# A change to a kernel

A Trainium2 kernel in raw Bass. Each change is traced through the code before it is run; then its result is given, and at the end why.

## The inputs

From the reference program:

~~~python
D_MODEL = 1024
BATCH = 1
SEQ = 256
DEPTH = 1
CHUNK = 64
D_MIX = D_MODEL
CONV_WIDTH = D_MIX // 2
CONV_GROUPS = 8
CONV_K = 3
HGRN_WIDTH = D_MIX - CONV_WIDTH
HGRN_HEADS = 4
HGRN_DK = HGRN_WIDTH // HGRN_HEADS
HGRN_DV = HGRN_WIDTH // HGRN_HEADS
N_PROJ_SLOTS = 7
PROJ_WIDTH = 3 * CONV_WIDTH + 4 * HGRN_WIDTH
MEM_LEN = 256
XATTN_HEADS = 4
XATTN_HEAD_DIM = D_MODEL // XATTN_HEADS
N_GROUPS = 4
EXPERTS_PER_GROUP = 4
N_EXPERTS = N_GROUPS * EXPERTS_PER_GROUP
TOPK_IN_GROUP = 2
D_EXPERT = D_MODEL // 2
EPS = 1e-6
DEPTH_2 = 2
GRID_W = 64
CTX_LEN = 256
HEAD_DIM = 64
ROPE_BASE = 10000.0
NEG_INF = -1e30
Q_BLOCK = 128
NA_HEADS = 8
NA_WIN_R = 8
NA_WIN_C = 16
NA_QCB = 16
NA_KCB = 32
NA_WIDTH = NA_HEADS * HEAD_DIM
NA_SCALE = HEAD_DIM ** -0.5
MLA_HEADS = 8
MLA_Q_LORA = 384
MLA_KV_LORA = 256
MLA_NOPE = 64
MLA_ROPE = 32
MLA_V = 64
MLA_QK = MLA_NOPE + MLA_ROPE
MLA_WIDTH = MLA_HEADS * MLA_V
MLA_SCALE = MLA_QK ** -0.5
DIFF_HEADS = 4
DIFF_D = 64
DIFF_V = 2 * DIFF_D
def setup_inputs(seed=0):
    out = dict(first_inputs(seed))
    for name, value in second_inputs(seed + 1).items():
        if name != "x":
            out[name + "_2"] = value
    return out
def setup_inputs(seed=0):
    import zlib
    import numpy as np
    out = dict(_drawn_inputs(seed))
    spreads = {}
    factors = {'hgrn_norm': 3.447,
     'xattn_norm': 8.0,
     'mem_norm': 8.0,
     'b_group': 8.0,
     'b_expert': 8.0,
     'final_norm': 2.722,
     'norm_g_2': 2.725,
     'na_rpb_2': 8.0,
     'na_q_g_2': 8.0,
     'na_k_g_2': 8.0,
     'mla_cq_g_2': 8.0,
     'mla_ckv_g_2': 7.041,
     'mla_q_g_2': 8.0,
     'mla_k_g_2': 8.0,
     'diff_q_g_2': 8.0,
     'diff_k_g_2': 8.0,
     'diff_lk1_2': 5.16,
     'diff_lq2_2': 8.0,
     'diff_lk2_2': 3.119,
     'diff_subln_g_2': 3.832}
    for name, (base, spread) in spreads.items():
        noise = np.random.default_rng([zlib.crc32(name.encode()), seed]).standard_normal(out[name].shape)
        drawn = base * np.exp(spread * noise) if base else spread * noise
        out[name] = __import__('jax').numpy.asarray(drawn.astype(out[name].dtype))
    for name, factor in factors.items():
        out[name] = (out[name] * factor).astype(out[name].dtype)
    return out
~~~

## The kernel

This version passes the check below. Parts that the changes do not touch are left out, as marked.

~~~python
from contextlib import ExitStack
import math
import concourse.bass as bass
from concourse import mybir
F32 = mybir.dt.float32
F32R = mybir.dt.float32r
U32 = mybir.dt.uint32
ALU = mybir.AluOpType
ACT = mybir.ActivationFunctionType
X_AXIS = mybir.AxisListType.X
P = 128
D = 1024
# ... lines 13 to 17 left out
SLOT = KT_D * 512
RING = 4
# ... lines 20 to 26 left out
LAYERS = 2
UNITS = 8
# ... lines 29 to 33 left out
BRANCHES = ["na", "mla", "diff"]
# ... lines 35 to 62 left out
        self.sem, self.name, self.count, self.book = sem, name, 0, book
    def step(self, *key):
        self.count += 1
        self.book["now"][(self.name, key)] = self.count
        return 1
    def at(self, *key):
        return self.book["before"].get((self.name, key), 1) if self.book["before"] is not None else 1
# ... lines 70 to 72 left out
def weight_chunks(w):
    def cols(ap, c0, n):
        return ap[:, c0:c0 + n].rearrange("(k p) n -> p k n", p=P)
    before, after = [], []
    for part in [4, 3, 5, 6, 1, 2, 0]:
        before.append((("mix", part), cols(w["w_in"][0], 512 * part, 512), ("mix", part, 1)))
    for half in range(2):
        before.append((("mixout", half), cols(w["w_out"][0], 512 * half, 512), ("mixout", half, TT - 1)))
    for n in range(2):
        before.append((("xk", n), cols(w["w_kv"][0], 512 * n, 512), ("xk", n, 1)))
    for n in range(2):
        before.append((("xv", n), cols(w["w_kv"][0], D + 512 * n, 512), ("xv", n, TT - 1)))
    for n in range(2):
        before.append((("xq", n), cols(w["w_q"][0], 512 * n, 512), ("xq", n, 1)))
    for n in range(2):
        before.append((("xo", n), cols(w["w_o"][0], 512 * n, 512), ("xo", n, TT - 1)))
    for l in range(LAYERS):
        win = w["w_in_2"][l]
        def add(key, src, *last):
            after.append((key, src, last))
        def add_split(key, c0, n, *last, of=win):
            src = cols(of, c0, n)
            after.append(((*key, "s0"), src[:, 0:KT_S, :], ("first", *key)))
            after.append(((*key, "s1"), src[:, KT_S:KT_D, :], last))
        def add_conditioning(l, numbers):
            for n in numbers:
                add(("ada", l, n), cols(w["w_ada_2"][l], 512 * n, 512), "ada", l, n)
        if l == 0:
            add_conditioning(l, range(4))
        for b, branch in enumerate(BRANCHES):
            if branch == "mla":
# ... lines 104 to 106 left out
                add(("mla", l, "ukv"), cols(w["w_ukv_2"][l], 0, 1024), "mla", l, "ukv", 3, 1)
                add(("mla", l, "uq"), cols(w["w_uq_2"][l], 0, 768), "mla", l, "uq", 3, 1)
            else:
                for part, c0 in zip("kvq", (C_NAK, C_NAV, C_NAQ) if branch == "na" else (C_DK, C_DV, C_DQ)):
                    add_split((branch, l, part), c0, 512, branch, l, part, 3)
                add_split(("z", l, b), C_Z + 512 * b, 512, "z", l, b, 3)
            if branch == "diff" and l + 1 < LAYERS:
# ... lines 114 to 121 stand in the diff
    return before, after
def tiles_of(l, what):
    return [0, 1, 2, 3] if l < LAYERS - 1 or what == "kv" else [2, 3]
def attention_units(l):
    return [(t, u) for t in tiles_of(l, "q") for u in range(UNITS)]
def load_program(sp, k):
    w = k.w
    before, after = weight_chunks(w)
    def load(n, chunks, ring):
        key, src, _ = chunks[n]
# ... lines 132 to 134 left out
        dst = k.pool6[:, slot * SLOT:slot * SLOT + src.shape[1] * src.shape[2]]
        k.loads[slot] += 1
        k.landed[key] = (slot, 16 * k.loads[slot])
        k.chunk_floats[key] = src.shape[1] * src.shape[2]
        sp.dma_start(dst.rearrange("p (k n) -> p k n", k=src.shape[1]), src).then_inc(k.slot_loaded[slot], 16)
# ... lines 140 to 161 left out
    for slot in range(MOE_RING):
# ... lines 163 to 165 left out
        else:
            sp.wait_ge(k.scores_done.sem, k.scores_done.at("x", TT - 1, HEADS1 - 1))
# ... lines 168 to 201 left out
    def load_bias(l):
        for t in range(TT):
            for r in range(2):
                for h in range(8):
                    at = w["rpb"][l, h, 7 - 2 * t - r, 0:1]
                    src = bass.AP(tensor=at.tensor, offset=at.offset, ap=[[1, 64], [127, 4], [1, 64]])
                    dst = k.bias[64 * r:64 * r + 64, t, h, :].rearrange("p (a b) -> p a b", a=4)
                    sp.dma_start(dst, src).then_inc(k.bias_loaded, 16)
# ... lines 210 to 212 left out
    for n in range(len(after)):
        key = after[n][0]
        if key == ("out", 0, 1, "s0"):
            sp.wait_ge(k.merged.sem, k.merged.at(0, 2, 1, 3))
            load_layer_vectors(1)
            load_bias(1)
# ... lines 219 to 224 stand in the diff
    sp.wait_ge(k.stored, 16)
def tensor_program(pe, k):
    readers = {}
    def wait(signal, *key):
        pe.wait_ge(signal.sem, signal.at(*key))
    def use(bank, signal, *key):
        if bank in readers:
# ... lines 232 to 234 left out
    def weights(key, kt, cols):
        slot, value = k.landed[key]
        pe.wait_ge(k.slot_loaded[slot], value)
        return k.pool6[:, slot * SLOT:slot * SLOT + kt * cols].rearrange("p (k n) -> p k n", k=kt)
    def split_weights(key, cols):
        if key[0] in ("na", "diff") and key[2:] in (("v", "s1"), ("q", "s0"), ("q", "s1")) or key[0] == "z" and key[2] != 1:
# ... lines 241 to 243 left out
        slot, _ = k.landed[key]
        parts = (k.split_ring[:, slot, HALF:HALF + KT_S * cols], k.split_ring[:, slot, 0:KT_S * cols])
# ... lines 246 to 250 left out
    def gemm_split(key, cols, groups, middle=None, between=None, ready=None, lhs=None):
        left_hi, left_lo = lhs or (k.h_hi, k.h_lo)
        banks = {}
        for part in range(2):
            w_hi, w_lo = split_weights((*key, "s%d" % part), cols)
            for step, tile, reader in groups:
# ... lines 257 to 260 left out
                for c in range(KT_S):
                    kt = KT_S * part + c
                    h_hi, h_lo = left_hi[:, kt, P * tile:P * tile + P], left_lo[:, kt, P * tile:P * tile + P]
                    out = banks[tile][:, 0:cols]
# ... lines 265 to 279 left out
    def gemm_rows(key, kt, cols, lhs, groups, out_cols=None):
        wt = weights(key, kt, cols)
        for step, tile, c0, n, reader in groups:
# ... lines 283 to 298 left out
    def transposes(step, blocks, reader, width=P):
        flip[0] += 1
        bank = k.bank_of[step] = use("T%d" % (flip[0] % 2), *reader)
# ... lines 302 to 306 left out
        for half in range(2):
# ... lines 308 to 314 left out
    bank = use("T0", k.cols_ready)
    for n in range(2):
        mm = nc.tensor.transpose(bank[:, P * n:P * n + P], k.col_rows[:, n, :], k.ident)
    mm.then_inc(k.turned.sem, k.turned.step("cols"))
# ... lines 319 to 321 left out
    def level_scores(n):
# ... lines 323 to 327 left out
        if size == 128:
# ... lines 329 to 332 left out
            mm.then_inc(k.scores_done.sem, k.scores_done.step("level", n, 0))
            return
        for half in range(2):
# ... lines 336 to 340 left out
            mm.then_inc(k.scores_done.sem, k.scores_done.step("level", n, half))
# ... lines 342 to 353 left out
        bank = use("O%d" % t, k.hgrn_out, t)
# ... lines 355 to 366 left out
    for half in range(2):
# ... lines 368 to 384 left out
    def cross_scores(n):
        t, h = units[n]
        bank = k.bank_of["x", t, h] = use("S%d" % (n % 2), k.probs_ready, "x", t, h)
# ... lines 388 to 390 left out
        mm.then_inc(k.scores_done.sem, k.scores_done.step("x", t, h))
# ... lines 392 to 396 left out
        bank = k.bank_of["xo_bank", t, h] = use("O%d" % (n % 2), k.cross_out, t, h)
# ... lines 398 to 416 left out
    bank = k.bank_of["router",] = gemm_bank(k.routed)
# ... lines 418 to 423 left out
    bank = k.bank_of["places",] = gemm_bank(k.places_read)
# ... lines 425 to 430 left out
    for bank in sorted(readers):
# ... lines 432 to 453 left out
        for part, bank, sem, freed in ((0, gate_bank, k.pair_gate, k.pair_silu), (1, up_bank, k.pair_up, k.pair_hidden)):
# ... lines 455 to 476 left out
        for half in range(2):
# ... lines 478 to 498 left out
        for part, (sem, freed) in enumerate([(k.moe_gate, k.moe_silu), (k.moe_up, k.moe_hidden)]):
# ... lines 500 to 542 left out
        bank = k.bank_of["ada", l, n] = gemm_bank(k.ada_rows_ready, l, n)
# ... lines 544 to 556 left out
    for l in range(LAYERS):
        for t in range(4):
            turn_normed(("h", l), t)
        def project(branch, part, kind, cols=512):
# ... lines 561 to 570 left out
        def attention(branch):
            dim, vd = QK_DIM[branch], V_DIM[branch]
            todo = attention_units(l)
            def scores(n):
# ... lines 575 to 584 left out
                mm.then_inc(k.scores_done.sem, k.scores_done.step(branch, l, t, u))
# ... lines 586 to 601 left out
            for n in range(len(todo) + 1):
# ... lines 603 to 608 left out
                if branch == "diff" and l + 1 < LAYERS:
# ... lines 610 to 613 left out
        for b, branch in enumerate(BRANCHES):
            def gate_product():
                gemm_split(("z", l, b), 512, [(("z", l, b, t), t, (k.z_read, l, b, t)) for t in tiles_of(l, "q")])
            if branch == "mla":
                project("mla", "ckv", "kv", cols=288)
                project("mla", "cq", "q", cols=384)
                gate_product()
                for part, kind, n in (("ckv", "kv", 2), ("cq", "q", 3)):
                    for t in tiles_of(l, kind):
                        wait(k.latent_normed, l, part, t)
                        src = k.ckv_rows if part == "ckv" else k.cq_rows
                        transposes((part, l, t), [src[:, t, P * c:P * c + P] for c in range(n)], (k.latent_turned, l, part, t))
                wait(k.latent_turned, l, "cq", 3)
                gemm_rows(("mla", l, "ukv"), 2, 1024, lambda c, t: k.ckvt[:, c, P * t:P * t + P],
                          [(("mla", l, "ukv", t, half), t, 512 * half, 512, (k.proj_read, "mla", l, "ukv", t, half))
                           for t in tiles_of(l, "kv") for half in range(2)])
# ... lines 630 to 632 left out
            for t in tiles_of(l, "kv"):
                turn_heads(branch, "k", t)
            if branch == "mla":
                gemm_rows(("mla", l, "uq"), 3, 768, lambda c, t: k.cqt[:, c, P * t:P * t + P],
                          [(("mla", l, "uq", t, half), t, 384 * half, 384, (k.proj_read, "mla", l, "uq", t, half))
                           for t in tiles_of(l, "q") for half in range(2)])
# ... lines 639 to 641 left out
            for t in tiles_of(l, "q"):
# ... lines 643 to 645 left out
            def turn_branch():
                for t in tiles_of(l, "q"):
                    wait(k.branch_gated, l, b, t)
                    transposes(("o", l, b, t), [k.o[:, t, P * c:P * c + P] for c in range(4)], (k.branch_turned, l, b, t))
# ... lines 650 to 659 stand in the diff
                           middle=turn_branch if half == 0 else None, between=branch_product)
        for t in tiles_of(l, "q"):
            for half in range(2):
# ... lines 663 to 672 left out
        for half in range(2):
            gemm_split(("out", l, half), 512,
                       [(("out", l, half, t), t, (k.layer_done, "x", l, t, half)) for t in tiles_of(l, "q")],
                       ready=(lambda t: (k.y_split, l, t, 1)) if half == 0 else None, lhs=(k.y_hi, k.y_lo))
def scalar_program(act, k):
    nc = k.nc
    def wait(signal, *key):
        act.wait_ge(signal.sem, signal.at(*key))
    def activate(out, in_, func, **more):
        return nc.scalar.activation(out, in_, func, **more)
    wait(k.cols_ready)
    for n, name in enumerate(["c_2", "c_ctx_2"]):
        ins = activate(k.sc[:, :, n], k.cols[:, COLS[name]:COLS[name] + 8], ACT.Silu)
    ins.then_inc(k.silu_c.sem, k.silu_c.step())
    wait(k.lb_diff)
    activate(k.lb, k.lb_raw, ACT.Sigmoid).then_inc(k.lb_ready.sem, k.lb_ready.step())
    for pair in range(2):
        wait(k.gemm_done, "mix", 4, pair)
        at = slice(512 * pair, 512 * pair + 512)
        bank = k.bank_of["mix", 4, pair]
        activate(k.lf[:, at], bank, ACT.Sigmoid)
        activate(k.kk[:, at], bank, ACT.Sigmoid, scale=-1.0).then_inc(k.mix_read.sem, k.mix_read.step(4, pair))
    for pair in range(2):
        wait(k.gemm_done, "mix", 3, pair)
        activate(k.qq[:, 512 * pair:512 * pair + 512], k.bank_of["mix", 3, pair], ACT.Copy)\
            .then_inc(k.mix_read.sem, k.mix_read.step(3, pair))
    wait(k.f_ready)
    activate(k.lf, k.lf, ACT.Ln).then_inc(k.logf_ready.sem, k.logf_ready.step())
    for t in range(TT):
        wait(k.gemm_done, "mix", 5, t)
        activate(k.v[:, t, :], k.bank_of["mix", 5, t], ACT.Copy).then_inc(k.mix_read.sem, k.mix_read.step(5, t))
    def level_exp(n):
# ... lines 705 to 707 left out
        activate(k.level_e, k.level_d, ACT.Exp).then_inc(k.level_exp.sem, k.level_exp.step(n))
    for part, dst, func in [(6, k.silu_g, ACT.Silu), (1, k.cc, ACT.Copy)]:
# ... lines 710 to 712 left out
        for pair in range(2):
            wait(k.gemm_done, "mix", part, pair)
            activate(dst[:, 512 * pair:512 * pair + 512], k.bank_of["mix", part, pair], func)\
# ... lines 716 to 736 left out
    def cross_exp(n):
# ... lines 738 to 741 left out
        activate(k.probs[:, n % 2, 0:TOK], k.bank_of["x", t, h][:, 0:TOK], ACT.Exp, bias=k.nmax[:, n % 4:n % 4 + 1],
                 accum_out=k.psums[:, n % 4:n % 4 + 1]).then_inc(k.probs_ready.sem, k.probs_ready.step("x", t, h))
    cross_exp(0)
    for n, (t, h) in enumerate(units):
# ... lines 746 to 750 left out
        activate(k.probs_t[:, n % 2, 0:TOK], k.bank_of["xp", t, h][:, 0:TOK], ACT.Copy)\
            .then_inc(k.probs_turned.sem, k.probs_turned.step("x", t, h))
        wait(k.pv_done, "x", t, h)
        activate(k.t_out[:, 2 * h:2 * h + 2, P * t:P * t + P],
# ... lines 755 to 757 left out
    activate(k.route_ge, k.route_ge, ACT.Exp).then_inc(k.route_exp.sem, k.route_exp.step("group"))
    wait(k.route_diff, "expert")
    activate(k.route_ee, k.route_ee, ACT.Exp).then_inc(k.route_exp.sem, k.route_exp.step("expert"))
    def expert(e, first):
        for pair in range(2):
# ... lines 763 to 765 left out
            activate(k.moe_g[:, pair, :], k.all_banks[pair], ACT.Silu).then_inc(k.moe_silu, 1)
    def weights_out(p):
        act.wait_ge(k.pair_turned, p + 1)
        activate(k.weighted_t, k.all_banks[4][:, 0:TOK], ACT.Copy).then_inc(k.pair_weights, 1)
    def expert_pair(p, first, last):
# ... lines 771 to 773 left out
        activate(k.pair_g, k.all_banks[0], ACT.Silu).then_inc(k.pair_silu, 1)
        act.wait_ge(k.pair_h_turned, p + 1)
        activate(k.pair_ht, k.all_banks[6].rearrange("p (c n) -> p c n", c=4), ACT.Copy).then_inc(k.pair_h_ready, 1)
        act.wait_ge(k.pair_down, p + 1)
        for half in range(2):
            activate(k.down_rows[:, 512 * half:512 * half + 512], k.all_banks[2 + half], ACT.Copy).then_inc(k.pair_rows, 1)
# ... lines 780 to 788 left out
    with act.Else():
        expert(0, True)
        expert(1, False)
        with act.Fori(1, N_EXPERTS // 2) as i:
# ... lines 793 to 800 stand in the diff
                wait(k.turned, "ada t", min(l + 1, LAYERS - 1), n - 2)
            elif n >= 2:
                wait(k.turned, "ada t", l, n - 2)
            elif l > 0:
                wait(k.turned, "ada t", l - 1, n + 2)
            activate(k.ada_rows[:, n % 2, :], k.bank_of["ada", l, n], ACT.Copy)\
                .then_inc(k.ada_rows_ready.sem, k.ada_rows_ready.step(l, n))
        def high_parts(*keys):
            for key in keys:
                slot, value = k.landed[key]
                act.wait_ge(k.slot_loaded[slot], value)
                n = k.chunk_floats[key]
                activate(k.split_ring[:, slot, HALF:HALF + n], k.pool6[:, slot * SLOT:slot * SLOT + n], ACT.Copy)\
                    .then_inc(k.weights_high.sem, k.weights_high.step(*key))
        halves = lambda *key: [(*key, "s0"), (*key, "s1")]
        next_halves = {"na": [*halves("mla", l, "ckv"), ("mla", l, "cq", "s0")],
                       "mla": [*halves("diff", l, "k"), ("diff", l, "v", "s0")]}
        if l == 0:
# ... lines 819 to 824 stand in the diff
                .then_inc(k.h_high.sem, k.h_high.step(l, t))
        high_parts(("na", l, "v", "s0"))
        def middle_high(n, tiles, *keys):
            if n == len(tiles) // 2 - 1:
                high_parts(*keys)
        def project(branch, part, kind, *ahead):
            for n, t in enumerate(tiles_of(l, kind)):
                wait(k.gemm_done, branch, l, part, t)
                bank = k.bank_of[branch, l, part, t]
                if part == "v":
                    dst, src = k.v[:, t, :], bank
                elif part == "ckv":
                    dst, src = k.ckv_rows[:, t, :], bank[:, 0:288]
                elif part == "cq":
                    dst, src = k.cq_rows[:, t, :], bank[:, 0:384]
                else:
                    dst, src = k.head_rows[:, t, 0:512], bank
                    if part == "q" and t in tiles_of(l, "kv"):
                        wait(k.turned, branch, l, "k", t, 1)
                activate(dst, src, ACT.Copy).then_inc(k.proj_read.sem, k.proj_read.step(branch, l, part, t))
                middle_high(n, tiles_of(l, kind), *ahead)
        def gate(b):
            if b > 0:
                wait(k.merged, l, b - 1, 1, 3)
            for t in tiles_of(l, "q"):
                wait(k.gemm_done, "z", l, b, t)
                activate(k.sz[b][:, t, :], k.bank_of["z", l, b, t], ACT.Silu).then_inc(k.z_read.sem, k.z_read.step(l, b, t))
        def turn_heads(branch, part, t):
            dim = QK_DIM[branch]
            dst = k.qt if part == "q" else k.kt
            for g in range(2):
                wait(k.turned, branch, l, part, t, g)
                activate(dst[0:dim, 4 * g:4 * g + 4, P * t:P * t + P],
# ... lines 858 to 860 left out
        for b, branch in enumerate(BRANCHES):
            if branch == "mla":
                project("mla", "ckv", "kv", ("mla", l, "cq", "s1"))
                high_parts(("z", l, b, "s0"))
                project("mla", "cq", "q", ("z", l, b, "s1"))
                gate(b)
                for t in tiles_of(l, "kv"):
                    for half in range(2):
                        wait(k.gemm_done, "mla", l, "ukv", t, half)
                        bank = k.bank_of["mla", l, "ukv", t, half].rearrange("p (h d) -> p h d", h=4)
                        activate(k.head_rows[:, t, 384 * half:384 * half + 384].rearrange("p (h d) -> p h d", h=4)[:, :, 0:64],
                                 bank[:, :, 0:64], ACT.Copy)
                        activate(k.v[:, t, 256 * half:256 * half + 256].rearrange("p (h d) -> p h d", h=4),
                                 bank[:, :, 64:128], ACT.Copy)\
                            .then_inc(k.proj_read.sem, k.proj_read.step("mla", l, "ukv", t, half))
            else:
                project(branch, "k", "kv", (branch, l, "v", "s1"))
                high_parts((branch, l, "q", "s0"))
                project(branch, "v", "kv", (branch, l, "q", "s1"))
            for t in tiles_of(l, "kv"):
                turn_heads(branch, "k", t)
            if branch == "mla":
                for t in tiles_of(l, "q"):
                    for half in range(2):
                        wait(k.gemm_done, "mla", l, "uq", t, half)
                        activate(k.head_rows[:, t, 384 * half:384 * half + 384],
                                 k.bank_of["mla", l, "uq", t, half][:, 0:384], ACT.Copy)\
                            .then_inc(k.proj_read.sem, k.proj_read.step("mla", l, "uq", t, half))
            else:
                high_parts(("z", l, b, "s0"))
                project(branch, "q", "q", ("z", l, b, "s1"))
                gate(b)
            for t in tiles_of(l, "q"):
                turn_heads(branch, "q", t)
            todo = attention_units(l)
            def exp(n):
# ... lines 897 to 901 left out
                activate(k.probs[:, n % 2, 0:keys], k.bank_of[branch, l, t, u][:, 0:keys], ACT.Exp,
                         bias=k.nmax[:, n % 4:n % 4 + 1], accum_out=k.psums[:, n % 4:n % 4 + 1])\
                    .then_inc(k.probs_ready.sem, k.probs_ready.step(branch, l, t, u))
            def turned_probs(n):
                t, u = todo[n]
                keys = 512 if t >= 2 else TOK
                wait(k.turned, "p", branch, l, t, u)
                if n >= 2:
# ... lines 910 to 916 stand in the diff
                    exp(n)
                if n >= 1:
                    turned_probs(n - 1)
# ... lines 920 to 927 stand in the diff
                    .then_inc(k.branch_turned.sem, k.branch_turned.step(l, b, t))
            steps = [(half, t) for half in range(2) for t in tiles_of(l, "q")]
            for n, (half, t) in enumerate(steps):
                wait(k.gemm_done, "gm", l, b, half, t)
                if n >= 2:
                    wait(k.merged, l, b, *steps[n - 2])
# ... lines 934 to 942 stand in the diff
                high_parts(*next_halves[branch][1:])
        for t in tiles_of(l, "q"):
            for half in range(2):
                wait(k.turned, "y", l, t, half)
                activate(k.y_hi[:, 4 * half:4 * half + 4, P * t:P * t + P],
# ... lines 948 to 951 left out
        high_parts(*halves("out", l, 0), *halves("out", l, 1))
def vector_program(dve, k):
    nc = k.nc
    v = nc.vector
    def wait(signal, *key):
        dve.wait_ge(signal.sem, signal.at(*key))
# ... lines 958 to 961 left out
    def rstd(sums, n, *key):
        v.tensor_scalar(sums, sums, 1.0 / n, EPS, ALU.mult, ALU.add).then_inc(k.mean_squares.sem, k.mean_squares.step(*key))
        wait(k.rstd_ready, *key)
    def norm(what, tile, src):
        slot = tile % 2
        if slot in xn_reader:
            wait(k.turned, *xn_reader[slot])
        xn_reader[slot] = (what, tile, 1)
        then(v.tensor_tensor_reduce(out=k.xn[:, slot, :], in0=src, in1=src, scale=1.0, scalar=0.0, op0=ALU.mult,
                                    op1=ALU.add, accum_out=k.ss[:, 0:1]))
        rstd(k.ss[:, 0:1], D, what, tile)
        v.tensor_scalar(k.xn[:, slot, :], src, k.ss[:, 0:1], None, ALU.mult)\
            .then_inc(k.norm_rows.sem, k.norm_rows.step(what, tile))
        wait(k.norm_rows, what, tile)
    def ht_out(what, tile, at, gain, shift=None):
        for half in range(2):
# ... lines 978 to 981 left out
            src = k.bank_of[what, tile, half].rearrange("p (c t) -> p c t", c=4)
            ins = v.tensor_tensor(dst, src, gain[:, 4 * half:4 * half + 4].unsqueeze(2).to_broadcast([P, 4, P]), ALU.mult)
            if shift is not None:
                then(ins)
                ins = v.tensor_tensor(dst, dst, shift[:, 4 * half:4 * half + 4].unsqueeze(2).to_broadcast([P, 4, P]), ALU.add)
            ins.then_inc(k.ht_ready.sem, k.ht_ready.step(what, tile, half))
    def col(name, at, n):
        return k.cols[:, COLS[name] + at:COLS[name] + at + n]
    def group_norm(x3, groups, dim, scratch, *key):
        sq = scratch[:, 0:groups * dim].rearrange("p (g d) -> p g d", g=groups)
        then(v.tensor_tensor(sq, x3, x3, ALU.mult))
        then(v.tensor_reduce(k.ss[:, 0:groups], sq, X_AXIS, ALU.add))
# ... lines 994 to 999 left out
    wait(k.turned, "cols")
    v.tensor_copy(k.cols, k.banks["T0"][:, 0:2 * P]).then_inc(k.cols_ready.sem, k.cols_ready.step())
# ... lines 1002 to 1021 left out
        at = slice(TOK * h, TOK * h + TOK)
# ... lines 1023 to 1026 left out
        at = slice(P * n, P * n + P)
# ... lines 1028 to 1042 left out
    def take_scores(n):
        size = (LEVELS + [0])[n]
        if size == P:
            wait(k.scores_done, "level", n, 0)
# ... lines 1047 to 1049 left out
        for half in range(2):
            wait(k.scores_done, "level", n, half)
            dst = k.near_scores[:, 512 * half:512 * half + 512].rearrange("p (b t) -> p b t", b=4)
            src = k.banks["S%d" % half].rearrange("p (b t) -> p b t", b=4)
            v.copy_predicated(dst, mask.bitcast(U32), src).then_inc(k.scores_taken.sem, k.scores_taken.step(n, half))
# ... lines 1055 to 1102 left out
        for half in range(2):
# ... lines 1104 to 1116 left out
    def cross_max(n):
        t, h = units[n]
        wait(k.scores_done, "x", t, h)
# ... lines 1120 to 1152 left out
    v.tensor_tensor(lg, k.bank_of["router",][:, 0:40].rearrange("p (t n) -> p t n", t=TT),
                    k.router_b.unsqueeze(1).to_broadcast([P, TT, 20]), ALU.add).then_inc(k.routed.sem, k.routed.step())
# ... lines 1155 to 1222 left out
    def expert_pair(p, first, last):
# ... lines 1224 to 1230 left out
        for g in range(4):
# ... lines 1232 to 1236 left out
            v.tensor_tensor(at, at, k.all_banks[6 + g % 2], ALU.add).then_inc(k.pair_summed, 1)
    def expert(e, first):
# ... lines 1239 to 1245 left out
        for t in range(TT):
            for half in range(2):
# ... lines 1248 to 1252 left out
                v.scalar_tensor_tensor(out=at, in0=k.all_banks[4 + g], scalar=k.combine[:, t, bass.ds(e, 1)], in1=at,
                                       op0=ALU.mult, op1=ALU.add).then_inc(k.moe_added, 1)
# ... lines 1255 to 1272 left out
    for t in range(TT):
        xt = k.x_rows[:, t, :]
        then(v.tensor_tensor_reduce(out=k.xn[:, t, :], in0=xt, in1=xt, scale=1.0, scalar=0.0, op0=ALU.mult, op1=ALU.add,
# ... lines 1276 to 1279 left out
    all_rows = lambda t: k.ctx_rows[:, t, :] if t < 2 else k.x_rows[:, t - 2, :]
    def take_conditioning(l, n):
# ... lines 1282 to 1284 left out
        v.tensor_reduce(dst, groups, X_AXIS, ALU.add).then_inc(k.ada_taken.sem, k.ada_taken.step(l, n))
    def finish_conditioning(l):
        wait(k.ada_taken, l, 3)
        for who in range(2):
            then(v.tensor_tensor(k.shift[:, who, :], k.shift[:, who, :], col("b_ada_2", 24 * l, 8), ALU.add))
            then(v.tensor_tensor(k.gain[:, who, :], k.gain[:, who, :], col("b_ada_2", 24 * l + 8, 8), ALU.add))
            then(v.tensor_scalar(k.gain[:, who, :], k.gain[:, who, :], 1.0, None, ALU.add))
# ... lines 1292 to 1295 left out
    for l in range(LAYERS):
# ... lines 1297 to 1300 left out
        for n in range(2):
            then(v.tensor_tensor_reduce(out=k.lam_products, in0=row("diff_lq%d_2" % (n + 1)), in1=row("diff_lk%d_2" % (n + 1)),
                                        scale=1.0, scalar=0.0, op0=ALU.mult, op1=ALU.add, accum_out=k.lam2[:, n:n + 1]))
        lam_init = 0.8 - 0.6 * math.exp(-0.3 * l)
        v.tensor_scalar(row("diff_subln_g_2"), row("diff_subln_g_2"), 1.0 - lam_init, None, ALU.mult)\
            .then_inc(k.lam_dots.sem, k.lam_dots.step(l))
        wait(k.lam_exp, l)
        then(v.tensor_tensor(k.neg_lam, k.lam2[:, 1:2], k.lam2[:, 0:1], ALU.subtract))
        then(v.tensor_scalar(k.neg_lam, k.neg_lam, -lam_init, None, ALU.add))
        if l == 0:
            for n in range(4):
                take_conditioning(l, n)
# ... lines 1313 to 1319 stand in the diff
        ht_out(("h", l), 3, P * 3, k.gain[:, 0, :], k.shift[:, 0, :])
        def head_norm(branch, part, t):
            dim = QK_DIM[branch]
            if branch == "mla":
# ... lines 1324 to 1334 left out
        def low_parts(*keys):
            for key in keys:
                slot, _ = k.landed[key]
                n = k.chunk_floats[key]
                wait(k.weights_high, *key)
                v.tensor_tensor(k.split_ring[:, slot, 0:n], k.pool6[:, slot * SLOT:slot * SLOT + n],
                                k.split_ring[:, slot, HALF:HALF + n].bitcast(F32), ALU.subtract)\
                    .then_inc(k.weights_split_dve.sem, k.weights_split_dve.step(*key))
        for branch in BRANCHES:
            b = BRANCHES.index(branch)
            if branch == "mla":
                for part, kind, n, rows, dst, name in (("ckv", "kv", 256, k.ckv_rows, k.ckvt, "mla_ckv_g_2"),
                                                       ("cq", "q", 384, k.cq_rows, k.cqt, "mla_cq_g_2")):
                    for t in tiles_of(l, kind):
                        wait(k.proj_read, "mla", l, part, t)
                        xt = rows[:, t, 0:n]
                        then(v.tensor_tensor_reduce(out=k.xn[:, 0, 0:n], in0=xt, in1=xt, scale=1.0, scalar=0.0,
                                                    op0=ALU.mult, op1=ALU.add, accum_out=k.ss[:, 0:1]))
# ... lines 1353 to 1356 left out
                for part, kind, n, rows, dst, name in (("ckv", "kv", 2, k.ckv_rows, k.ckvt, "mla_ckv_g_2"),
                                                       ("cq", "q", 3, k.cq_rows, k.cqt, "mla_cq_g_2")):
                    for t in tiles_of(l, kind):
# ... lines 1360 to 1364 left out
            for n, t in enumerate(tiles_of(l, "kv")):
                head_norm(branch, "k", t)
                if branch != "mla" and n == 1:
                    low_parts((branch, l, "v", "s1"))
            if branch != "mla":
                low_parts((branch, l, "q", "s0"), (branch, l, "q", "s1"), ("z", l, b, "s0"))
            for n, t in enumerate(tiles_of(l, "q")):
                head_norm(branch, "q", t)
                if branch != "mla" and n == 0:
                    low_parts(("z", l, b, "s1"))
            todo = attention_units(l)
            vd = V_DIM[branch]
            def unit_max(n):
# ... lines 1378 to 1380 left out
                wait(k.scores_done, branch, l, t, u)
                v.tensor_reduce(k.nmax[:, n % 4:n % 4 + 1], bank[:, 0:keys], X_AXIS, ALU.max, negate=True)\
                    .then_inc(k.max_ready.sem, k.max_ready.step(branch, l, t, u))
            def unit_out(n):
# ... lines 1385 to 1390 left out
                if branch == "diff":
                    at = k.o[:, t, vd * (u // 2):vd * (u // 2) + vd]
                    if u % 2:
                        then(v.tensor_tensor(rs, rs, k.neg_lam, ALU.mult))
                        ins = v.scalar_tensor_tensor(out=at, in0=bank, scalar=rs, in1=at, op0=ALU.mult, op1=ALU.add)
# ... lines 1396 to 1401 left out
            for n in range(len(todo) + 2):
# ... lines 1403 to 1406 left out
                if branch == "diff" and l + 1 < LAYERS and n - 2 in CONDITIONING_AT:
                    take_conditioning(l + 1, CONDITIONING_AT.index(n - 2))
            if branch == "diff" and l + 1 < LAYERS:
                finish_conditioning(l + 1)
            for t in tiles_of(l, "q"):
# ... lines 1412 to 1418 left out
            for n, (half, t) in enumerate([(half, t) for half in range(2) for t in tiles_of(l, "q")]):
                at = k.y[:, t, 512 * half:512 * half + 512]
                wait(k.gm_read, l, b, half, t)
                wait(k.gemm_done, "br", l, b, half, t)
                bank = k.bank_of["br", l, b, half, t]
                if b == 0:
                    ins = v.tensor_tensor(at, bank, k.sg[:, n % 2, :], ALU.mult)
                else:
                    then(v.tensor_tensor(k.sg[:, n % 2, :], bank, k.sg[:, n % 2, :], ALU.mult))
                    ins = v.tensor_tensor(at, at, k.sg[:, n % 2, :], ALU.add)
                ins.then_inc(k.merged.sem, k.merged.step(l, b, half, t))
        for t in tiles_of(l, "q"):
# ... lines 1431 to 1436 left out
        for n in (4, 5):
            for who in (["ctx", "x"] if l == 0 else ["x"]):
                wait(k.gemm_done, "gate", l, n, who)
                at = k.gates[:, 0 if who == "x" else 1, 512 * (n - 4):512 * (n - 4) + 512]
                v.tensor_tensor(at, at, k.bank_of["gate", l, n, who], ALU.add)\
                    .then_inc(k.gate_ready.sem, k.gate_ready.step(l, n, who))
        wait(k.gate_ready, l, 5, "x")
        for half in range(2):
            for t in tiles_of(l, "q"):
                wait(k.gemm_done, "out", l, half, t)
                wait(k.turned, "y", l, t, half)
                tmp = k.y[:, t, 512 * half:512 * half + 512]
                at = all_rows(t)[:, 512 * half:512 * half + 512]
# ... lines 1450 to 1455 stand in the diff
    g = nc.gpsimd
    def wait(signal, *key):
        pool.wait_ge(signal.sem, signal.at(*key))
# ... lines 1459 to 1471 left out
    for n, size in enumerate(LEVELS):
        wait(k.level_exp, n)
        if n >= 2:
            wait(k.scores_done, "level", n - 2, 0 if n == 2 else 1)
        half = lambda ap, side: ap.rearrange("p (b two s) -> p b two s", two=2, s=size)[:, :, side, :]
# ... lines 1477 to 1483 left out
    for l in range(LAYERS):
        def low_parts(*keys):
            for key in keys:
                slot, _ = k.landed[key]
                n = k.chunk_floats[key]
                wait(k.weights_high, *key)
                g.tensor_tensor(k.split_ring[:, slot, 0:n], k.pool6[:, slot * SLOT:slot * SLOT + n],
                                k.split_ring[:, slot, HALF:HALF + n].bitcast(F32), ALU.subtract)\
                    .then_inc(k.weights_split.sem, k.weights_split.step(*key))
# ... lines 1493 to 1496 left out
        halves = lambda *key: [(*key, "s0"), (*key, "s1")]
        low_parts(("na", l, "k", "s0"))
        for t in range(3):
            power(1, ("h", l), t)
        low_parts(("na", l, "k", "s1"))
# ... lines 1502 to 1505 left out
        low_parts(("na", l, "v", "s0"))
        pool.wait_ge(k.bias_loaded, 16 * 32 * (l + 1))
        mask = k.colmask.unsqueeze(1).to_broadcast([P, 32, 64])
        for t in range(TT):
            rows = k.bias[:, t, :, :].rearrange("p h (a b) -> p (h a) b", b=64)
            ins = g.tensor_tensor(rows, rows, mask, ALU.add)
        ins.then_inc(k.bias_ready.sem, k.bias_ready.step(l))
        pool.wait_ge(k.rowv_loaded, 16 * (l + 1))
        def finish_heads(branch, part, t):
# ... lines 1515 to 1520 left out
            if branch != "na" and t >= 2:
# ... lines 1522 to 1531 left out
                ins = g.tensor_tensor(x2, tmp[:, 2], tmp[:, 3], ALU.add)
            ins.then_inc(k.heads_ready.sem, k.heads_ready.step(branch, l, part, t))
            wait(k.heads_ready, branch, l, part, t)
        for b, branch in enumerate(BRANCHES):
            if branch == "mla":
                low_parts(("mla", l, "cq", "s1"), ("z", l, b, "s0"))
                for part, kind in (("ckv", "kv"), ("cq", "q")):
                    for t in tiles_of(l, kind):
                        power(1, "latent", l, part, t)
                    if part == "ckv":
                        low_parts(("z", l, b, "s1"))
            for t in tiles_of(l, "kv"):
# ... lines 1544 to 1554 stand in the diff
                low_parts(*halves("diff", l, "k"), ("diff", l, "v", "s0"))
        low_parts(*halves("out", l, 0), *halves("out", l, 1))
def build_program(nc, w, book):
    with ExitStack() as stack:
        def sb(name, cols):
            return stack.enter_context(nc.sbuf_tensor(name, [P, cols], F32))[:, :]
        def sem(name):
            return stack.enter_context(nc.semaphore(name))
# ... lines 1563 to 1573 left out
        qt, kt = k.pool6[:, RING * SLOT:(RING + 1) * SLOT], k.pool6[:, (RING + 1) * SLOT:]
# ... lines 1575 to 1591 left out
        k.cols = sb("cols", 2 * P)
# ... lines 1593 to 1598 left out
        k.lam2, k.neg_lam = small[:, 34:36], small[:, 36:37]
# ... lines 1600 to 1604 left out
        k.lam_products, k.minus_half = small[:, 192:256], small[:, 256:264]
        k.selected, k.places, k.longest = split(small[:, 264:296], 2), small[:, 296:328], small[:, 328:329]
        constant = lambda name: k.const[:, CONST[name][0]:sum(CONST[name])]
        k.ident, k.reverse, k.colmask, k.rank = (constant(name) for name in ("ident", "reverse", "colmask", "rank"))
# ... lines 1609 to 1614 stand in the diff
        k.cq_rows, k.ckv_rows = split(k.v_flat[:, 0:1536], 4), split(o_flat[:, 0:1152], 4)
        k.probs, k.probs_t = split(pp[:, 0:1024], 2), split(pp[:, 1024:2048], 2)
        k.xn = split(pp, 2)
        k.rope_tmp = pp[:, 1024:2048]
        k.bias = aux.rearrange("p (t h n) -> p t h n", t=TT, h=8)
        k.ogt, k.sg = split(aux[:, 0:2048], 4), split(aux[:, 3072:4096], 2)
        k.sz = [split(y_flat[:, 0:2048], 4), split(aux[:, 2048:4096], 4), split(aux[:, 2048:4096], 4)]
        k.cqt, k.ckvt = split(aux[:, 0:1536], 3), split(qt[:, 0:1024], 2)
        k.gates = split(k.v_flat, 2)
        k.ada_rows = split(head[:, 0:1024], 2)
        k.qq, k.kk, k.b, k.lf = (qt[:, 1024 * n:1024 * n + 1024] for n in range(4))
# ... lines 1626 to 1633 left out
        k.cross_q, k.cross_k, k.cross_v = split(qt[:, 0:2048], 8), split(kt[:, 0:2048], 8), split(y_flat[:, 0:2048], 2)
# ... lines 1635 to 1646 left out
        k.mem_loaded = sem("mem_loaded")
        k.router_loaded = sem("router_loaded")
        k.ctx_loaded = sem("ctx_loaded")
# ... lines 1650 to 1655 stand in the diff
        k.moe_gate = sem("moe_gate")
        k.moe_silu = sem("moe_silu")
        k.moe_up = sem("moe_up")
# ... lines 1659 to 1678 left out
        k.scores_done = signal("scores_done")
# ... lines 1680 to 1693 left out
        k.lam_exp = signal("lam_exp")
# ... lines 1695 to 1721 left out
        k.lam_dots = signal("lam_dots")
# ... lines 1723 to 1733 left out
        k.layer_done = signal("layer_done")
# ... lines 1735 to 1742 left out
        with nc.Block() as block:
            @block.sync
            def _(sp):
                load_program(sp, k)
            @block.tensor
            def _(pe):
                tensor_program(pe, k)
            @block.scalar
            def _(act):
                scalar_program(act, k)
            @block.vector
            def _(dve):
                vector_program(dve, k)
            @block.gpsimd
            def _(pool):
# ... lines 1758 to 1765 left out
        at, n = CONST[name]
# ... lines 1767 to 1772 left out
    key = np.arange(grid_w)
# ... lines 1774 to 1800 left out
    for name, at in COLS.items():
# ... lines 1802 to 1821 left out
~~~

## The check

Each version is built for the chip and then run in the instruction-level simulator with its race detector on. The run must end, and the outputs must be finite and agree with the reference within bounds. A version can fail by a data race, a semaphore race, a deadlock, NaN or inf, wrong values, a read of memory that it has not written, or a refusal by the build. The simulator fills memory that was never written with NaN and refuses most reads of bytes that still belong to an earlier tile.

## Change 1, to the kernel above

~~~diff
--- before.py
+++ after.py
@@ -114,8 +114,6 @@
                 add_conditioning(l + 1, range(4))
             for half in range(2):
                 add_split(("gm", l, b, half), C_GM + 1024 * b + 512 * half, 512, "gm", l, b, half, 3)
-                add(("br", l, b, half), cols(w["w_br_2"][l, b], 512 * half, 512), "br", l, b, half, 3)
-                after[-2], after[-1] = after[-1], after[-2]
         add_conditioning(l, range(4, 6))
         for half in range(2):
             add_split(("out", l, half), 512 * half, 512, "out", l, half, 3, of=w["w_out_2"][l])
@@ -219,6 +217,12 @@
         if key[0] == "ada" and key[2] == 4:
             sp.wait_ge(k.pv_done.sem, k.pv_done.at("diff", key[1], 3, UNITS - 1))
             load_gate_bias(key[1])
+        if key[0] == "gm" and key[3:] == (1, "s1"):
+            _, l, b = key[:3]
+            sp.wait_ge(k.scores_done.sem, k.scores_done.at(BRANCHES[b], l, 3, UNITS - 1))
+            for half in range(2):
+                src = w["w_br_2"][l, b][:, 512 * half:512 * half + 512].rearrange("(k p) n -> p k n", p=P)
+                sp.dma_start(k.branch_w[:, half], src).then_inc(k.branch_w_loaded[half], 16)
         load(n, after, RING2)
     sp.wait_ge(k.layer_done.sem, k.layer_done.at("x", LAYERS - 1, 3, 1))
     sp.dma_start(w["out"][0].rearrange("(t p) d -> p t d", p=P), k.x_rows).then_inc(k.stored, 16)
@@ -650,10 +654,10 @@
                 wait(k.branch_turned, l, b, 3)
             for half in range(2):
                 def branch_product(t):
-                    wbr = weights(("br", l, b, half), 4, 512)
+                    pe.wait_ge(k.branch_w_loaded[half], 16 * (len(BRANCHES) * l + b + 1))
                     bank = k.bank_of["br", l, b, half, t] = use("S%d" % (t % 2), k.merged, l, b, half, t)
                     for c in range(4):
-                        mm = nc.tensor.matmul(bank, k.ogt[:, c, P * t:P * t + P], wbr[:, c, :], start=(c == 0), stop=(c == 3))
+                        mm = nc.tensor.matmul(bank, k.ogt[:, c, P * t:P * t + P], k.branch_w[:, half, c, :], start=(c == 0), stop=(c == 3))
                     mm.then_inc(k.gemm_done.sem, k.gemm_done.step("br", l, b, half, t))
                 gemm_split(("gm", l, b, half), 512,
                            [(("gm", l, b, half, t), t, (k.gm_read, l, b, half, t)) for t in tiles_of(l, "q")],
@@ -793,8 +797,6 @@
             for j in range(2):
                 expert(2 * i + j, False)
     for l in range(LAYERS):
-        wait(k.lam_dots, l)
-        activate(k.lam2, k.lam2, ACT.Exp).then_inc(k.lam_exp.sem, k.lam_exp.step(l))
         def conditioning_rows(l, n):
             wait(k.gemm_done, "ada", l, n)
             if n >= 4:
@@ -819,6 +821,8 @@
             for n in range(4):
                 conditioning_rows(l, n)
         high_parts(*halves("na", l, "k"))
+        wait(k.lam_dots, l)
+        activate(k.lam2, k.lam2, ACT.Exp).then_inc(k.lam_exp.sem, k.lam_exp.step(l))
         for t in range(4):
             wait(k.ht_ready, ("h", l), t, 1)
             activate(k.h_hi[:, :, P * t:P * t + P], k.h_new[:, t % 2], ACT.Copy)\
@@ -910,7 +914,7 @@
                     wait(k.pv_done, branch, l, *todo[n - 2])
                 activate(k.probs_t[:, n % 2, 0:keys], k.bank_of["p", branch, l, t, u][:, 0:keys], ACT.Copy)\
                     .then_inc(k.probs_turned.sem, k.probs_turned.step(branch, l, t, u))
-            ahead = halves("gm", l, b, 0)
+            ahead = [*halves("gm", l, b, 0), ("gm", l, b, 1, "s0")]
             last_unit = len(todo) - 1
             for n in range(len(todo) + 1):
                 if n < len(todo):
@@ -920,8 +924,8 @@
                 if branch == "diff" and l + 1 < LAYERS:
                     if n in CONDITIONING_AT:
                         conditioning_rows(l + 1, CONDITIONING_AT.index(n))
-                if n in (last_unit - 3, last_unit):
-                    high_parts(ahead[n == last_unit])
+                if n in (last_unit - 4, last_unit - 2, last_unit):
+                    high_parts(ahead[(n - last_unit + 4) // 2])
             for t in tiles_of(l, "q"):
                 wait(k.turned, "o", l, b, t)
                 activate(k.ogt[:, :, P * t:P * t + P], k.bank_of["o", l, b, t].rearrange("p (c t) -> p c t", c=4), ACT.Copy)\
@@ -934,9 +938,7 @@
                 activate(k.sg[:, n % 2, :], k.bank_of["gm", l, b, half, t], ACT.Sigmoid)\
                     .then_inc(k.gm_read.sem, k.gm_read.step(l, b, half, t))
                 if half == 0:
-                    middle_high(n, tiles_of(l, "q"), ("gm", l, b, 1, "s0"))
-                    if n == len(tiles_of(l, "q")) - 1:
-                        high_parts(("gm", l, b, 1, "s1"))
+                    middle_high(n, tiles_of(l, "q"), ("gm", l, b, 1, "s1"))
                 elif branch != "diff":
                     middle_high(n - len(tiles_of(l, "q")), tiles_of(l, "q"), next_halves[branch][0])
             if branch != "diff":
@@ -1313,7 +1315,8 @@
             finish_conditioning(l)
         wait(k.ada_ready, l)
         for t in range(4):
-            norm(("h", l), t, all_rows(t))
+            if l == 0 or t >= 2:
+                norm(("h", l), t, all_rows(t))
             if t >= 1:
                 who = 1 if t - 1 < 2 else 0
                 ht_out(("h", l), t - 1, P * (t - 1), k.gain[:, who, :], k.shift[:, who, :])
@@ -1450,6 +1453,9 @@
                 then(v.tensor_tensor(tmp, k.bank_of["out", l, half, t],
                                      k.gates[:, 0 if t >= 2 else 1, 512 * half:512 * half + 512], ALU.mult))
                 v.tensor_tensor(at, at, tmp, ALU.add).then_inc(k.layer_done.sem, k.layer_done.step("x", l, t, half))
+                if l + 1 < LAYERS and half == 1 and t < 2:
+                    wait(k.layer_done, "x", l, t, half)
+                    norm(("h", l + 1), t, all_rows(t))
         wait(k.layer_done, "x", l, 3, 1)
 def gpsimd_program(pool, k):
     nc = k.nc
@@ -1544,11 +1550,11 @@
                 finish_heads(branch, "k", t)
             for t in tiles_of(l, "q"):
                 finish_heads(branch, "q", t)
-            low_parts(*halves("gm", l, b, 0))
+            low_parts(*halves("gm", l, b, 0), ("gm", l, b, 1, "s0"))
             if branch == "diff":
                 for t in tiles_of(l, "q"):
                     power(4, "o", l, t)
-            low_parts(*halves("gm", l, b, 1))
+            low_parts(("gm", l, b, 1, "s1"))
             if branch == "na":
                 low_parts(*halves("mla", l, "ckv"), ("mla", l, "cq", "s0"))
             elif branch == "mla":
@@ -1609,6 +1615,7 @@
         k.before, k.iota, k.pick_x, k.pick_ctx = (constant(name) for name in ("before", "iota", "pick_x", "pick_ctx"))
         k.cos_diff, k.sin_diff, k.cos_mla, k.sin_mla = (constant(name) for name in ("cos_diff", "sin_diff", "cos_mla", "sin_mla"))
         k.qt, k.kt = split(qt, 8), split(kt, 8)
+        k.branch_w = qt.rearrange("p (h k n) -> p h k n", h=2, k=4)
         k.v, k.o, k.y = split(k.v_flat, 4), split(o_flat, 4), split(y_flat, 4)
         k.head_rows = split(head, 4)
         k.h_new = y_flat[:, 0:2048].rearrange("p (t c n) -> p t c n", t=2, c=KT_D)
@@ -1650,6 +1657,7 @@
         k.rowv_loaded = sem("rowv_loaded")
         k.bias_loaded = sem("bias_loaded")
         k.gate_bias_loaded = sem("gate_bias_loaded")
+        k.branch_w_loaded = [sem("branch_w_loaded%d" % half) for half in range(2)]
         k.final_norm_loaded = sem("final_norm_loaded")
         k.stored = sem("stored")
         k.slot_loaded = [sem("slot_loaded%d" % n) for n in range(MOE_RING)]
~~~

### Trace

1. Hunks in order.
- `weight_chunks`: the two `br` chunks per branch and their swap go; gm chunks become gm0s0, gm0s1, gm1s0, gm1s1.
- `load_program`: before gm1s1, a wait on `scores_done` and two DMAs into `k.branch_w[:, half]`, sem `branch_w_loaded[half]`.
- `branch_product`: waits that sem and reads `k.branch_w`.
- ACT: the `lam_dots` wait and `Exp` move after conditioning rows and `high_parts(na k)`.
- ACT: `ahead` gets gm1s0, at `last_unit` -4, -2, 0; gm1s1 moves to the middle of half 0.
- DVE: `norm` of tiles 0, 1 of layer 1 moves into layer 0's output loop (`k.xn`, `k.ss`).
- Pool: gm1s0 low part moves ahead of `power(4, "o")`.
- `k.branch_w` aliases `qt`; two semaphores are new.

2. Shape and legality of `branch_w`. `qt` is one SLOT, KT_D*512 = 8*512 = 4096 floats (D=1024, P=128). The view (h=2, k=4, n=512) is 4096 floats, exact. The DMA destination is [128, 4, 512], partitions in dim 0; the source `(k p) n -> p k n` of 512 rows matches. The matmul reads 512 fp32 columns from SBUF into one bank, within the Trainium skill's PSUM limit of one bank. Nothing closes against it.

3. Do the DMAs overwrite live `qt`? The wait is on `scores_done.at(BRANCHES[b], l, 3, UNITS - 1)`. `attention_units` ends at (3, 7) in both layers (tiles [0..3], then [2,3]). The last scores matmul increments it, and the Trainium skill (TensorE page) says matmuls complete in program order, so all earlier score reads are done. ACT's writes to `qt` came before those scores. In mla, `k.ckvt` = `qt[:, 0:1024]` is read by the ukv product, issued before attention. Closed.

4. Does the next writer of `qt` wait for the branch products?
- na to mla: DVE writes `ckvt` after its merge loop, whose `wait(k.gemm_done, "br", l, b, half, t)` covers half 1, tile 3. Closed.
- mla to diff: ACT's q copies follow `gate(2)`, which has `wait(k.merged, l, b - 1, 1, 3)`. Closed.
- diff l=0 to na l=1: the next writer is ACT's copy into `k.y_hi`, which lies on the bytes of `qt`; it waits `k.turned` of `y`, a later PE instruction than every br product, and `turn_heads` then waits `k.turned` of the new q, later still. Closed by PE completion order.

5. Semaphore values. `branch_w_loaded[half]` gets 16 per (l, b): 16, 32, 48 in layer 0, then 64, 80, 96. The wait is `16 * (3l + b + 1)`, the same. The next DMA on that semaphore follows the next branch's scores, which PE issues after its present wait passed, so one DMA is in flight per semaphore. The full 16 is waited, as the Trainium skill (DMA page) demands. Closed.

6. Can SP's new wait starve attention? Chunks queued behind it are gm1s1, the next branch or ada 4, 5. The ada(l+1, 0..3) chunks that diff attention consumes stand before gm. ACT needs gm0s0, gm0s1, gm1s0 in attention at n=27, 29, 31 of 32 units. The slot count RING2 is left out. The old order needed gm0s0, br0, gm0s1 resident at n=31, before any was freed, so the passing code already holds three. Now it is again three: for na, gm1s0 waits at most on z s1, consumed before attention. For diff in layer 0 a three-slot ring would free gm1s0's slot by the ada 3 product, at a `CONDITIONING_AT` unit within the same loop. In layer 1 (16 units) the points are 11, 13, 15. Index (n - last + 4)//2 gives 0, 1, 2. Closed.

7. Low and high order. ACT's order is gm0s0, gm0s1, gm1s0, then gm1s1 at tile index 1 (index 0 in layer 1); Pool's is the same. Pool's wait for gm1s0 before `power(4, "o")` depends on ACT at the last unit, which does not need `o`'s norm. gm1s1's slot is freed at worst by part 0 of gm half 0, issued before the first `gemm_done` of that half. Closed.

8. Does the early `norm` deadlock? At layer 0, half 1, t=0, DVE waits `rstd_ready`. Pool reaches `power(1, ("h", 1), 0)` only after `low_parts(("na", 1, "k", "s0"))`, which waits ACT's high part. ACT now does that part before `wait(k.lam_dots, 1)`; with the old order DVE could not have reached `lam_dots` and the wait would close a cycle. The chunk's slot comes from an out half-0 chunk, already consumed. ACT's `out` high parts and Pool's low parts do not need DVE's later output steps. PE's half-1 out banks are at worst freed by half-0 `layer_done`. Power 0 and 1 precede the k s1 low part, matching DVE's order. No cycle.

9. Bytes of the early `norm`. Its source is `ctx_rows`, complete after both halves; `wait(k.layer_done, "x", l, t, half)` covers the write. `k.xn` shares `pp` with probs and `rope_tmp`; attention and head work of layer 0 ended before merging. `xn_reader` keeps the WAR wait. Tile 2 then waits `turned` of tile 0, which PE turns after its out products. The loop's `ht_out` calls remain for all t. Closed.

10. The moved `lam` Exp in layer 0. DVE still has `wait(k.lam_exp, l)` before `take_conditioning(0, n)`, while ACT now runs `conditioning_rows(0, 0..3)` first. ACT's row 3 waits `gemm_done` ada 3 and `turned` "ada t" 1. Transposes alternate T0 and T1, and bank reuse waits a reader. If the ada turns use that helper, turn 2 waits `ada_taken(0, 0)`, which DVE gives only after `lam_exp`. Is ada product 3 issued before turn 2? If the order is product n, turn n, then PE, DVE and ACT wait on one another; if the turns lag by one, product 3 precedes turn 2, turns 0 and 1 need no new DVE work, and ACT reaches Exp.

11. The deciding lines, the body after `gemm_bank(k.ada_rows_ready, l, n)`, are left out. What is printed: `k.ada_rows` is doubled by `n % 2`, and ACT waits only `turned` n-2, a lag that serves products ahead of turns. The wait is never on turn n-1. So the printed lines agree with the lagged order, but do not prove it. After row 3, `high_parts(na k)` needs slots freed by ada products only, so no further DVE dependency stands before Exp.

12. Weighing. The aliasing of `qt` is the riskiest new access and closes on `scores_done` before it and `gemm_done`/`merged`/`turned` after it. The early norm closes by the moved Exp. One doubt stays: the layer 0 conditioning cycle, which would show as a hang. No printed line completes it, and the double buffer points the other way. The forecast is a pass, with deadlock as the alternative.

Verdict before the run: it passes the check (chance of passing: 71 in 100).

### Result

The version passed the check.

## Why change 1 passed

A near version deadlocked:

~~~text
DeadlockException: Deadlock detected!
simulate(): machine quiescent with 30 timeline(s) still parked — deadlock:
  core 0 I-12460: parked on SemWait { wait: SyncWait { sync_type: semaphore, id: 202, ant_name: Some("rstd_ready"), wait_mode: sem_ge_imm, wait_value: Some(53), wait_reg: None }, receive_overhead_ns: 7 }
  core 0 I-13612: parked on SemWait { wait: SyncWait { sync_type: semaphore, id: 145, ant_name: Some("weights_high"), wait_mode: sem_ge_imm, wait_value: Some(39), wait_reg: None }, receive_overhead_ns: 35 }
[cut]
~~~

From that version to this one:

~~~diff
--- before.py
+++ after.py
@@ -798,6 +798,4 @@
                 expert(2 * i + j, False)
     for l in range(LAYERS):
-        wait(k.lam_dots, l)
-        activate(k.lam2, k.lam2, ACT.Exp).then_inc(k.lam_exp.sem, k.lam_exp.step(l))
         def conditioning_rows(l, n):
             wait(k.gemm_done, "ada", l, n)
@@ -824,4 +822,6 @@
                 conditioning_rows(l, n)
         high_parts(*halves("na", l, "k"))
+        wait(k.lam_dots, l)
+        activate(k.lam2, k.lam2, ACT.Exp).then_inc(k.lam_exp.sem, k.lam_exp.step(l))
         for t in range(4):
             wait(k.ht_ready, ("h", l), t, 1)
~~~

The easiest break is the norm moved into layer 0's output loop: `norm(("h", l + 1), t, all_rows(t))` makes DVE wait `rstd_ready` before it can leave the loop and give `lam_dots` for layer 1. Pool does `power(1, ("h", l), t)` only after `low_parts(("na", l, "k", "s0"))`, which waits `weights_high` from ACT. This version keeps it right because `high_parts(*halves("na", l, "k"))` now stands before `wait(k.lam_dots, l)`.

In the near version that wait opened ACT's layer loop. The cycle was DVE on Pool, Pool on ACT, ACT on DVE. The message shows two sides: `rstd_ready` at 53, likely the tile 0 norm of layer 1, and `weights_high` at 39. Layer 0 makes 8 (na) + 6 (mla) + 8 (diff) + 12 (gm) + 4 (out) = 38 high parts, so 39 is `("na", 1, "k", "s0")`. ACT's own parked wait falls in the cut part.

The rule is in the code: each engine runs its stream in order, so a wait must not precede the increment on which its own signaller depends. The passing kernel before the change was safe with the old order because layer 1's norms came after DVE's `lam_dots`.

The trace in hindsight. The forecast was right. Step 8 decided it: it named the cycle through `rstd_ready`, `weights_high` and `lam_dots`, and the moved `Exp` that opens it, which is the near version's deadlock. Steps 6, 7 and 11 rested in part on the unprinted ring size and `CONDITIONING_AT`, and steps 10 and 11 on the left-out `ada` body; step 4 leaned on unprinted writers of `ckvt`. The pass settles the layer 0 conditioning doubt of steps 10 and 11: no cycle arises there in the simulator. It also shows no race reported on `branch_w` over `qt`; a chip run is not run.

To carry over. When work that waits on another engine moves earlier across a layer boundary, follow that engine's in-order stream back to every wait it depends on, and check that none needs a signal the moved work now delays.
